# A change to a kernel

A Trainium2 kernel in Tile. Each change is traced through the code before it is run; then its result is given, and at the end why.

## The inputs

From the reference program:

~~~python
D_MODEL = 1024
BATCH = 1
SEQ = 256
DEPTH = 2
N_HEADS = 8
N_KV_HEADS = 2
HEAD_DIM = 64
Q_PER_KV = N_HEADS // N_KV_HEADS
ATTN_WIDTH = N_HEADS * HEAD_DIM
KV_WIDTH = N_KV_HEADS * HEAD_DIM
N_BRANCH = 3
CMP_LEN = 32
CMP_STRIDE = 16
CMP_HIDDEN = 128
SEL_LEN = 64
SEL_TOPK = 16
N_LOCAL_SEL = 2
WINDOW = 512
Q_BLOCK = 64
CONV_WIDTH = D_MODEL // 2
CONV_KERNEL = 31
MIX_WIDTH = ATTN_WIDTH + CONV_WIDTH
IN_WIDTH = ATTN_WIDTH + 6 * KV_WIDTH + N_HEADS * N_BRANCH + 2 * CONV_WIDTH
ROPE_THETA = 500000.0
ROPE_DIM = HEAD_DIM // 4
D_FF = 7 * D_MODEL // 2
N_EXPERTS = 8
TOP_K = 2
MOE_BLOCK = 128
EPS = 1e-6
GRID_W = 64
CTX_LEN = 256
N_MIXERS = 4
ROPE_THETA_2 = 10000.0
NEG_INF = -1e30
Q_BLOCK_2 = 128
D_FF_2 = -(-(8 * D_MODEL) // (3 * 256)) * 256
SWA_HEADS = D_MODEL // HEAD_DIM
SWA_KV_HEADS = 4
SWA_WINDOW = 128
NA_HEADS = D_MODEL // HEAD_DIM
NA_KH = 8
NA_KW = 16
NA_QCB = 16
NA_SLAB = 2 * NA_KW
POOL_WINDOWS = (2, 4, 8, 16)
POOL_GROUPS = len(POOL_WINDOWS)
def setup_inputs(seed=0):
    out = dict(first_inputs(seed))
    for name, value in second_inputs(seed + 1).items():
        if name != "x":
            out[name + "_2"] = value
    return out
def setup_inputs(seed=0):
    import zlib
    import numpy as np
    out = dict(_drawn_inputs(seed))
    spreads = {}
    factors = {'q_norm_g': 5.591,
     'k_norm_g': 4.055,
     'cmp_pos_k': 7.355,
     'conv_ln_b': 3.106,
     'b_ada_2': 6.117,
     'g_mix_2': 8.0,
     'g_ffn_2': 3.683,
     'swa_g_q_2': 8.0,
     'swa_g_k_2': 8.0,
     'swa_sink_2': 8.0,
     'na_g_q_2': 8.0,
     'na_g_k_2': 8.0,
     'na_rpb_2': 8.0}
    for name, (base, spread) in spreads.items():
        noise = np.random.default_rng([zlib.crc32(name.encode()), seed]).standard_normal(out[name].shape)
        drawn = base * np.exp(spread * noise) if base else spread * noise
        out[name] = jnp.asarray(drawn.astype(out[name].dtype))
    for name, factor in factors.items():
        out[name] = (out[name] * factor).astype(out[name].dtype)
    return out
~~~

## The kernel

This version passes the check below. Parts that the changes do not touch are left out, as marked.

~~~python
from contextlib import ExitStack
import math
import numpy as np
import concourse.bass as bass
import concourse.tile as tile
from concourse import mybir
F32 = mybir.dt.float32
F32R = mybir.dt.float32r
BF16 = mybir.dt.bfloat16
I32 = mybir.dt.int32
AF = mybir.ActivationFunctionType
OP = mybir.AluOpType
AX = mybir.AxisListType
PSUM = bass.MemoryType.PSUM
D = 1024
S = 256
HD = 64
EPS = 1e-6
# ... lines 19 to 23 left out
def _const_array():
    parts = []
    pos = 0
    def add(name, a):
        nonlocal pos
        a = np.asarray(a, np.float32).reshape(128, -1)
        CONST_COLS[name] = (pos, pos + a.shape[1])
        pos += a.shape[1]
# ... lines 32 to 50 left out
    add("flip", (p[None, :] == (p // 64 * 64 + 63 - p % 64)[:, None]).astype(np.float32))
# ... lines 52 to 70 left out
def bc(ap, shape):
    return ap.to_broadcast(shape)
class Net:
    def __init__(self, tc, ctx, a, out):
        self.tc = tc
        self.nc = tc.nc
        self.a = a
        self.out = out
        self.ctx = ctx
        P = lambda name, **kw: ctx.enter_context(tc.tile_pool(name=name, **kw))
        self.const = P("const", bufs=1)
        self.wp = P("weights", bufs=1)
        self.xp = P("resid", bufs=1)
        self.ps = P("psum", bufs=1, space=PSUM)
        self.small = P("small", bufs=3)
        self.dram = P("scratch", bufs=1, space=bass.MemoryType.DRAM)
    def acc(self, name="acc"):
        return self.ps.tile([128, 512], F32, tag="acc", bufs=4, name=name)
    def mm(self, name="mm", dt=F32):
        return self.ps.tile([128, 512], dt, tag="mm", bufs=4, name=name)
    def slab(self, src, nk, n, name="w"):
        nc = self.nc
        res = []
        for k0 in range(0, nk, 4):
            raw = self.wp.tile([128, 4, 512], F32, tag="raw", bufs=self.nraw, name=name + "_raw")
            kk = min(4, nk - k0)
            nc.sync.dma_start(raw[:, :kk, :n], src[k0 * 128:(k0 + kk) * 128, :].rearrange("(k p) n -> p k n", p=128))
            for i in range(0, kk, 2):
                hi = self.wp.tile([128, 2, 512], F32R, tag="whi", bufs=self.nhi, name=name + "_hi")
                lo = self.wp.tile([128, 2, 512], F32R, tag="wlo", bufs=self.nhi, name=name + "_lo")
                nc.scalar.activation(hi[:, :, :n], raw[:, i:i + 2, :n], AF.Copy)
                nc.vector.tensor_tensor(lo[:, :, :n], raw[:, i:i + 2, :n], hi[:, :, :n].bitcast(F32), op=OP.subtract)
                for k in range(2):
                    res.append((hi[:, k, :n], lo[:, k, :n]))
        return res
    def slab256(self, src, name="w"):
        nc = self.nc
        raw = self.wp.tile([128, 4, 512], F32, tag="raw", bufs=self.nraw, name=name + "_raw")
        r = raw.rearrange("p a (b n) -> p (a b) n", b=2)
        nc.sync.dma_start(r, src.rearrange("(k p) n -> p k n", p=128))
        res = []
        for i in range(2):
            hl = [self.wp.tile([128, 2, 512], F32R, tag=tag, bufs=self.nhi, name=name + tag) for tag in ("whi", "wlo")]
            self.split(hl[0], hl[1], raw[:, 2 * i:2 * i + 2])
            hi, lo = (y.rearrange("p a (b n) -> p (a b) n", b=2) for y in hl)
            res += [(hi[:, k], lo[:, k]) for k in range(4)]
        return res
    def mm3(self, out, lh, ll, rh, rl, start, stop, **kw):
        mm = self.nc.tensor.matmul
        mm(out, lh, rh, start=start, stop=False, **kw)
        mm(out, lh, rl, start=False, stop=False, **kw)
        mm(out, ll, rh, start=False, stop=stop, **kw)
    def split(self, hi, lo, src):
        self.nc.scalar.activation(hi, src, AF.Copy)
        self.nc.vector.tensor_tensor(lo, src, hi.bitcast(F32), op=OP.subtract)
    def setup(self):
        nc, a, const = self.nc, self.a, self.const
# ... lines 128 to 134 stand in the diff
        self.identr = const.tile([128, 128], F32R, name="identr")
        nc.vector.tensor_copy(self.identr, self.ident)
        self.flipr = const.tile([128, 128], F32R, name="flipr")
        nc.vector.tensor_copy(self.flipr, c["flip"])
        self.identb = const.tile([128, 128], BF16, name="identb")
        nc.vector.tensor_copy(self.identb, self.ident)
        self.x = self.xp.tile([128, 2, D], F32, name="x")
# ... lines 142 to 147 stand in the diff
        tmp = z[:, 0:384]
        nc.sync.dma_start(tmp, a["consts"][:, cw:])
        for i, nm in enumerate(("above", "below", "tri")):
            t = const.tile([128, 128], BF16, name=nm + "b")
            nc.vector.tensor_copy(t, tmp[:, i * 128:(i + 1) * 128])
            setattr(self, nm + "b", t)
        self.onesb = const.tile([128, 128], BF16, name="onesb")
        nc.vector.memset(self.onesb, 1.0)
        self.mean512 = const.tile([128, 128], F32, name="mean512")
        nc.vector.memset(self.mean512, 1.0 / 512)
        rows = z[:, 384:512]
        nc.vector.memset(rows, 0.0)
        r = 0
        self.col = {}
        self.col_at = {}
        self.cols = const.tile([128, 128], F32, name="cols")
        def add(key, src, n):
            nonlocal r
            nc.sync.dma_start(rows[r:r + n, :], src)
            self.col[key] = self.cols[:, r:r + n]
            self.col_at[key] = r
            r += n
        for l in range(2):
            for nm in ("conv_b", "conv_ln_g", "conv_ln_b"):
                add((nm, l), a[nm][l].rearrange("(k p) -> k p", p=128), 4)
        add("c", a["c_2"].rearrange("o (k p) -> (o k) p", p=128), 8)
        add("cc", a["c_ctx_2"].rearrange("(k p) -> k p", p=128), 8)
        for l in range(2):
            for nm in ("cmp_pos_k", "cmp_pos_v"):
                n = 16
                for h in range(2):
                    nc.sync.dma_start(rows[r:r + n, h * 64:(h + 1) * 64], a[nm][l][h * 16:(h + 1) * 16, :])
                self.col[(nm, l)] = self.cols[:, r:r + n]
                r += n
        add(("attn_norm_g", 1), a["attn_norm_g"][1].rearrange("(k p) -> k p", p=128), 8)
        add(("ffn_norm_g", 0), a["ffn_norm_g"][0].rearrange("(k p) -> k p", p=128), 8)
        assert r <= 128
        pt = self.mm()
        nc.tensor.transpose(pt[:, :128], rows, self.ident)
        nc.vector.tensor_copy(self.cols, pt[:, :128])
        cwr = z[:62, 512:1024]
        nc.sync.dma_start(cwr, a["conv_w"].rearrange("l k c -> (l k) c"))
        taps = z[:, 0:256].rearrange("p (l j k) -> p l j k", l=2, j=4)
        nc.gpsimd.memset(taps[:, :, :, 31:], 0.0)
        for j in range(4):
            pt = self.mm()
            nc.tensor.transpose(pt[:, :62], cwr[:, j * 128:(j + 1) * 128], self.ident[:62, :62])
            nc.vector.tensor_scalar(taps[:, :, j, :31], pt[:, :62].rearrange("p (l k) -> p l k", l=2), 0.5, None, op0=OP.mult)
        self.wcol = const.tile([128, 2, 4, 4, 8], F32, name="wcol")
        for q in range(4):
            for r in range(4):
                nc.vector.tensor_copy(self.wcol[32 * r:32 * r + 32, :, :, q, :].rearrange("p l j g -> p (l j) g"),
                                      taps[32 * q:32 * q + 32, :, :, r::4].rearrange("p l j g -> p (l j) g"))
        self.cin = self.dram.tile([2, 4, 128, 288], F32, name="cin")
        self.rope_tables(z[:, 1024:])
        self.ada_setup()
    def rope_tables(self, z):
        nc, a, const = self.nc, self.a, self.const
        pi = const.tile([128, 3], I32, name="pos_i")
        nc.vector.memset(pi, 0)
        pos = a["positions"]
        nc.sync.dma_start(pi[:, 0:2], pos.rearrange("o (t p) -> p (o t)", p=128))
        for h in range(2):
            nc.sync.dma_start(pi[15 * h:15 * h + 15, 2:3],
                                bass.AP(tensor=pos.tensor, offset=pos.offset + 31, ap=[[16, 15], [1, 1]]))
        pf = const.tile([128, 3], F32, name="pos_f")
        nc.vector.tensor_copy(pf, pi)
        z = z[:, :120].rearrange("p (i a f) -> p i a f", i=5, a=3)
        ang = z[:, 4]
        nc.vector.tensor_tensor(ang, bc(pf[:, :, None], [128, 3, 8]), bc(self.c["invf"][:, None, :], [128, 3, 8]),
                                op=OP.mult)
        self.rope1 = const.tile([128, 2, 3, 8], F32, name="rope1")
        two_pi = 2 * math.pi
        c1 = 6.28125
        c2 = float(np.float32(np.round((two_pi - c1) * 2 ** 21) / 2 ** 21))
        c3 = two_pi - c1 - c2
        magic = 1.5 * 2 ** 23
        for i, shift in ((0, 0.25), (1, 0.0)):
            n, r = z[:, 2 * i], z[:, 2 * i + 1]
            nc.vector.tensor_scalar(n, ang, 1 / two_pi, shift, op0=OP.mult, op1=OP.add)
            nc.vector.tensor_scalar(n, n, magic, None, op0=OP.add)
            nc.vector.tensor_scalar(n, n, magic, None, op0=OP.subtract)
            nc.vector.scalar_tensor_tensor(r, n, -c1, ang, op0=OP.mult, op1=OP.add)
            nc.vector.scalar_tensor_tensor(r, n, -c2, r, op0=OP.mult, op1=OP.add)
            nc.vector.scalar_tensor_tensor(r, n, -c3, r, op0=OP.mult, op1=OP.add)
            if i == 0:
                nc.vector.tensor_scalar(r, r, math.pi / 2, None, op0=OP.add)
# ... lines 235 to 245 stand in the diff
        e.tensor_tensor(t, r, r, op=OP.mult)
        e.tensor_tensor(t, t, v, op=OP.mult)
        if e is self.nc.vector:
            e.scalar_tensor_tensor(u, t, -10.0 / 3.0, t, op0=OP.add, op1=OP.mult)
            e.scalar_tensor_tensor(r, u, 5.0, r, op0=OP.add, op1=OP.mult)
            e.scalar_tensor_tensor(t, r, -27.0 / 1024.0, r, op0=OP.mult, op1=OP.mult)
            e.tensor_tensor(t, t, v, op=OP.mult)
            e.scalar_tensor_tensor(r, t, 0.5625, r, op0=OP.add, op1=OP.mult)
        else:
            e.tensor_scalar(u, t, 0.375, -1.25, op0=OP.mult, op1=OP.add)
            e.tensor_tensor(u, u, t, op=OP.mult)
            e.tensor_scalar(u, u, 1.875, None, op0=OP.add)
            e.tensor_tensor(r, r, u, op=OP.mult)
            e.tensor_tensor(t, r, r, op=OP.mult)
            e.tensor_tensor(t, t, v, op=OP.mult)
            e.tensor_scalar(t, t, -0.5, 1.5, op0=OP.mult, op1=OP.add)
            e.tensor_tensor(r, t, r, op=OP.mult)
    def row_rstd(self, x, pool):
        nc = self.nc
# ... lines 265 to 271 stand in the diff
            pool = pool or es.enter_context(self.tc.tile_pool(name="norm", bufs=1))
            for h, t0, a, b in srcs:
                xs = [pool.tile([128, D], F32, tag=tag, bufs=bufs, name="xs") for _ in range(2)]
# ... lines 275 to 281 stand in the diff
                    for i in range(2):
                        for t in range(2):
                            o = 256 * i + 128 * t
                            nc.tensor.transpose(pt[:, o:o + 128], xs[t][:, (k + i) * 128:(k + i + 1) * 128], self.ident)
                    dst = [z[:, k:k + 2, t0 * 128:t0 * 128 + 256] for z in (xh, xl)]
                    p2 = pt.rearrange("p (i t) -> p i t", i=2)
                    if b is None:
                        for i in range(2):
                            nc.scalar.activation(dst[0][:, i], p2[:, i], AF.Copy, scale=a[:, k + i:k + i + 1])
                            nc.vector.scalar_tensor_tensor(dst[1][:, i], p2[:, i], a[:, k + i:k + i + 1],
                                                           dst[0][:, i].bitcast(F32), op0=OP.mult, op1=OP.subtract)
                        continue
                    v = pool.tile([128, 2, 256], F32, tag="v", bufs=2, name="v")
                    for i in range(2):
                        if k % 4 == 0:
                            nc.scalar.activation(v[:, i], p2[:, i], AF.Identity, scale=a[:, k + i:k + i + 1],
                                                 bias=b[:, k + i:k + i + 1])
                        else:
                            nc.vector.tensor_scalar(v[:, i], p2[:, i], a[:, k + i:k + i + 1], b[:, k + i:k + i + 1],
                                                    op0=OP.mult, op1=OP.add)
                    self.split(dst[0], dst[1], v)
    def mcol(self, i, who, part):
        o = 48 * who + 8 * part
        return self.mcols[:, i, o:o + 8]
    def to_T(self, hi, lo, src, t, T=None):
        nc = self.nc
        for h in range(2):
            pt = self.mm("xt")
            for k in range(4):
                nc.tensor.transpose(pt[:, k * 128:(k + 1) * 128], src[:, (4 * h + k) * 128:(4 * h + k + 1) * 128],
                                    self.ident)
            v = pt.rearrange("p (k t) -> p k t", k=4)
            self.split(hi[:, 4 * h:4 * h + 4, t * 128:(t + 1) * 128], lo[:, 4 * h:4 * h + 4, t * 128:(t + 1) * 128], v)
    def brow(self, pool, src, n, tag, bufs=1, eng=None):
        t = pool.tile([128, n], F32, tag=tag, bufs=bufs, name=tag)
        (eng or self.nc.gpsimd).dma_start(t, bass.AP(tensor=src.tensor, offset=src.offset, ap=[[0, 128], [1, n]]))
        return t
    def head_rms(self, pool, v, gains, tag="hsq", bufs=1, eng="PP"):
        nc = self.nc
        H = v.shape[1]
        sq = pool.tile([128, H, HD], F32, tag=tag, bufs=bufs, name="hsq")
# ... lines 323 to 329 stand in the diff
            e[1].tensor_tensor(v[:, h0:h1], v[:, h0:h1], bc(g[:, None, :], [128, h1 - h0, HD]), op=OP.mult)
    def sigmoid_(self, out, x):
        nc = self.nc
        nc.scalar.activation(out, x, AF.Tanh, scale=0.5)
        nc.vector.tensor_scalar(out, out, 0.5, 0.5, op0=OP.mult, op1=OP.add)
    def mixer1(self, l):
        nc, a, tc = self.nc, self.a, self.tc
        P = 128
        x = self.x
        with ExitStack() as es:
            pool = es.enter_context(tc.tile_pool(name=f"mix{l}", bufs=1))
            if l == 0:
                g_row = self.brow(pool, a["attn_norm_g"][l], D, "s4", 3, nc.sync)
            xh = pool.tile([P, 8, S], F32R, tag="xh", name="xh")
            xl = pool.tile([P, 8, S], F32R, tag="xl", name="xl")
            w_in = a["w_in"][l]
            if l:
                self.norm_T(xh, xl, [(x, 0, self.col[("attn_norm_g", 1)], None)], pool, "s4", 3)
            for t in range(2 - 2 * l):
                r = self.row_rstd(x[:, t], pool)
                xs = pool.tile([P, D], F32, tag="s4", bufs=3, name="xs")
                nc.vector.scalar_tensor_tensor(xs, x[:, t], r, g_row, op0=OP.mult, op1=OP.mult)
                self.to_T(xh, xl, xs, t)
            mc = []
            pr = pool.tile([P, 2, 12, HD], F32, tag="pr", name="pr")
            cv = pool.tile([P, 2, 4, HD], F32, name="cv")
            v = pool.tile([P, 2, 2, 2, HD], F32, name="v")
            gt = pool.tile([P, 2, 24], F32, name="gates")
            w0 = self.slab(w_in[:, 512:1024], 8, 512, "wkv")
            for t, pt in enumerate(self.proj_tok(w0, xh, xl, range(2), 512)):
                nc.scalar.activation(cv[:, t].rearrange("p h d -> p (h d)"), pt[:, :256], AF.Copy)
                nc.vector.tensor_copy(pr[:, t, 8:10].rearrange("p h d -> p (h d)"), pt[:, 256:384])
                nc.vector.tensor_copy(v[:, t, 0].rearrange("p h d -> p (h d)"), pt[:, 384:512])
            if l == 0:
                self.setup2(pool.tile([P, 1152], F32, tag="rep2", bufs=1, name="setup"))
            qg = self.brow(pool, a["q_norm_g"][l], HD, "qg")
            kg = self.brow(pool, a["k_norm_g"][l].rearrange("b d -> (b d)"), 3 * HD, "kg")
            w0 = self.slab(w_in[:, 1024:1304], 8, 280, "wkw")
            for t, pt in enumerate(self.proj_tok(w0, xh, xl, range(2), 280)):
                nc.vector.tensor_copy(pr[:, t, 10:12].rearrange("p h d -> p (h d)"), pt[:, :128])
                nc.vector.tensor_copy(v[:, t, 1].rearrange("p h d -> p (h d)"), pt[:, 128:256])
                self.sigmoid_(gt[:, t], pt[:, 256:280])
            w0 = self.slab(w_in[:, 0:512], 8, 512, "wq")
            for t, pt in enumerate(self.proj_tok(w0, xh, xl, range(2), 512)):
                nc.scalar.activation(pr[:, t, 0:8].rearrange("p h d -> p (h d)"), pt, AF.Copy)
            fill = self.conv(l, pool, xh, xl, mc)
            def steps(i):
                for _ in range(self.pre[i]):
                    next(fill, None)
            kcT, vb = self.compress(l, pool, cv, kg)
            steps(0)
            qT = pool.tile([P, 8, S], F32R, name="qT")
            kT = pool.tile([P, 2, 2, 2, S], F32R, name="kT")
            for t in range(2):
                self.head_rms(pool, pr[:, t], [(0, 8, qg), (8, 10, kg[:, 64:128]), (10, 12, kg[:, 128:192])], "s4", 3)
                self.rope16(pool, pr[:, t], self.rope1[:, 0, t], self.rope1[:, 1, t], P)
                hl = pool.tile([P, 8, 2, HD], F32R, tag="s4", bufs=3, name="hl")
# ... lines 387 to 394 left out
                kl = pool.tile([P, 4, 2, 2, HD], F32R, tag="s4", bufs=3, name="kl")
# ... lines 396 to 434 left out
    def compressed(self, pool, qT, kcT, gt):
# ... lines 436 to 439 left out
        for t in range(2):
# ... lines 441 to 450 left out
            mx = self.small.tile([P, 8], F32, tag="cmx", name="cmx")
# ... lines 452 to 455 left out
            sm = self.small.tile([P, 8], F32, tag="csm", name="csm")
# ... lines 457 to 473 left out
    def rope16(self, pool, v, cos, sin, np_):
        nc = self.nc
        H = v.shape[1]
        t1 = pool.tile([128, H, 8], F32, tag="ra", bufs=1, name="ra")[:np_]
        t2 = pool.tile([128, H, 8], F32, tag="rb", bufs=1, name="rb")[:np_]
        cb = bc(cos[:np_, None, :], [np_, H, 8])
        sb = bc(sin[:np_, None, :], [np_, H, 8])
# ... lines 481 to 487 left out
    def attn1_head(self, pool, h, kv, qT, kT, gt):
        nc = self.nc
        P = 128
        mx = self.small.tile([P, 2, 2], F32, tag="amx", name="amx")
        sm = self.small.tile([P, 2, 2], F32, tag="asm", name="asm")
# ... lines 493 to 527 left out
    def compress(self, l, pool, cv, kg):
# ... lines 529 to 531 left out
        for t in range(2):
            pt = self.mm("cvt")
            for i in range(4):
                nc.tensor.transpose(pt[:HD, i * P:(i + 1) * P], cv[:, t, i], self.ident)
            src = pt[:HD].rearrange("p (a h n l) -> p a l h n", a=2, h=2, l=16)
            for i in range(2):
                dst = R[0:HD, i, :, :30].rearrange("p l (h n) -> p l h n", h=2)
                m = 8 if t == 0 else 7
                nc.vector.tensor_copy(dst[:, :, :, 8 * t:8 * t + m], src[:, i, :, :, :m])
                dst = R[HD:P, i, :, :30].rearrange("p l (h n) -> p l h n", h=2)
# ... lines 542 to 547 left out
        for i, nm in enumerate(("k", "v")):
            nc.vector.tensor_copy(R[:, i, :, 30:31], self.col[("cmp_pos_" + nm, l)][:, :, None])
            src = a["cmp_w1_" + nm][l].rearrange("(u k d) h -> u d k h", u=2, d=HD)
            for k0 in (0, 8):
                w1 = pool.tile([P, 8, P], F32, tag="cw1", bufs=3, name="cw1")
                for u in range(2):
                    nc.sync.dma_start(w1[u * HD:(u + 1) * HD], src[u][:, k0:k0 + 8])
                for k in range(8):
                    q = 32 * (k % 4)
                    nc.tensor.matmul(ph[q:q + 32, i * P:(i + 1) * P], R[:, i, k0 + k, :], w1[:, k, :], start=k0 + k < 4,
                                     stop=k0 + k >= 12, tile_position=(0, q))
        part = pool.tile([P, 256], F32, tag="sg", bufs=1, name="hidp")
        nc.vector.tensor_copy(part, ph[:, :256])
        ph = self.mm("hid2")
        for i in range(2):
            nc.tensor.matmul(ph[:, i * 32:(i + 1) * 32], part[:, i * P:(i + 1) * P], self.c["d32"], start=True, stop=True)
        w2 = pool.tile([P, 3, HD], F32, name="cw2")
        for i, nm in enumerate("kvv"):
            nc.sync.dma_start(w2[:, i], a["cmp_w2_" + nm][l])
        hv = ph[:, :64].rearrange("p (i n) -> p i n", i=2)
        pos = self.small.tile([P, 2], F32, tag="cpos", name="cpos")
        nc.vector.tensor_copy(pos, hv[:, :, 30])
        hx = pool.tile([P, 2, 30], F32, name="cmphx")
        nc.vector.tensor_tensor(hx, hv[:, :, :30], bc(pos[:, :, None], [P, 2, 30]), op=OP.add)
        t1 = pool.tile([P, 2, 30], F32, name="cmpt1")
        nc.vector.tensor_tensor(t1, hx, hx, op=OP.mult)
        nc.vector.tensor_scalar(t1, t1, 0.044715, 1.0, op0=OP.mult, op1=OP.add)
        nc.vector.tensor_tensor(t1, t1, hx, op=OP.mult)
        nc.scalar.activation(t1, t1, AF.Tanh, scale=math.sqrt(2.0 / math.pi))
        nc.vector.tensor_scalar(t1, t1, 0.5, 0.5, op0=OP.mult, op1=OP.add)
        nc.vector.tensor_tensor(hx, hx, t1, op=OP.mult)
        pk = self.mm("kc")
        nc.tensor.matmul(pk[:30, :HD], hx[:, 0], w2[:, 0], start=True, stop=True)
        kc = pool.tile([P, 1, HD], F32, name="kc")
        nc.vector.tensor_copy(kc[:30, 0], pk[:30, :HD])
        self.head_rms30(pool, kc, kg[:, 0:64])
        self.rope16(pool, kc[:30], self.rope1[:, 0, 2], self.rope1[:, 1, 2], 30)
        kl = pool.tile([P, 2, 2, HD], F32R, name="kcl")
        self.split(kl[:30, 0, 0], kl[:30, 1, 0], kc[:30, 0])
        nc.vector.tensor_copy(kl[:30, :, 1], kl[:30, :, 0].bitcast(F32))
        pt = self.mm("kct", F32R)
        for i in range(2):
            nc.tensor.transpose(pt[:, i * 32:i * 32 + 30], kl[:30, i].rearrange("p a d -> p (a d)"), self.identr[:30, :30])
        kcT = pool.tile([P, 2, 2, 16], F32R, name="kcT")
        nc.gpsimd.memset(kcT.bitcast(F32), 0.0)
        nc.vector.tensor_copy(kcT[:, :, :, :15], pt[:, :64].bitcast(F32).rearrange("p (i n) -> p i n", i=2)[:, :, :30]
                              .rearrange("p i (h n) -> p i h n", h=2))
        gr = pool.tile([P, 4, 2, 16], F32, name="gvr")
        nc.vector.memset(gr[:, :, :, 15:], 0.0)
        for kv in range(2):
            nc.vector.tensor_copy(gr[:, 2 * kv:2 * kv + 2, :, :15].rearrange("p c j n -> p (c j) n"),
                                  bc(hx[:, 1, None, kv * 15:(kv + 1) * 15], [P, 4, 15]))
        pv = self.mm("vc")
        nc.tensor.matmul(pv[:, :P], gr.rearrange("p c j n -> p (c j n)"), w2[:, 1:3].rearrange("p j d -> p (j d)"), start=True,
                         stop=True)
        vf = pool.tile([P, P], F32, name="vcf")
        nc.vector.tensor_tensor(vf, pv[:, :P], self.c["blockdiag"], op=OP.mult)
        return kcT, vf
    def head_rms30(self, pool, kc, g):
        nc = self.nc
# ... lines 608 to 614 stand in the diff
        P = 128
        rep = pool.tile([P, 4, 288], F32, tag=f"rep{1 + j % 2}", bufs=1, name="rep")
        d = self.cin[l, j]
        nc.gpsimd.dma_start(bass.AP(tensor=d.tensor, offset=d.offset, ap=[[288, 4], [4 * 288, 32], [1, 288]]), hp[:, j])
        nc.gpsimd.dma_start(rep.rearrange("p q x -> p (q x)")[:, :1148],
                            bass.AP(tensor=d.tensor, offset=d.offset, ap=[[1, 4], [4 * 288, 32], [1, 1148]]))
        ws = pool.tile([P, 32, 32], F32, tag="s4", bufs=3, name="ws")
        nc.vector.tensor_tensor(ws, bc(self.wcol[:, l, j].rearrange("p q g -> p (q g)")[:, :, None], [P, 32, 32]),
                                bc(self.c["d32"][:, None, :], [P, 32, 32]), op=OP.mult)
        pt = self.mm("cv")
        for g in range(8):
            for q in range(4):
                nc.tensor.matmul(pt[32 * q:32 * q + 32, :S], ws[:, 8 * q + g, :], rep[:, q, 4 * g:4 * g + S],
                                 start=g == 0, stop=g == 7, tile_position=(0, 32 * q))
        nc.scalar.activation(y[:, j], pt[:, :S], AF.Identity, bias=self.col[("conv_b", l)][:, j:j + 1])
    def conv(self, l, pool, xh, xl, parts):
        nc = self.nc
        P = 128
        w_in = self.a["w_in"][l]
        hp = pool.tile([P, 4, 288], F32, name="hpad")
        nc.gpsimd.memset(hp[:, :, :30], 0.0)
        nc.gpsimd.memset(hp[:, :, 286:], 0.0)
        y = pool.tile([P, 4, S], F32, tag="pr", name="cy")
        for j in range(4):
            if j % 2 == 0:
                wa, wg = (self.slab256(w_in[:, o + 128 * j:o + 128 * j + 256], "wu") for o in (1304, 1816))
            pt = self.acc("glu")
            for o, w in ((0, wa), (256, wg)):
                for k in range(8):
                    js = slice(j % 2 * P, j % 2 * P + P)
                    self.mm3w(pt[:, o:o + S], w[k][0][:, js], w[k][1][:, js], xh[:, k, :], xl[:, k, :], k == 0, k == 7)
            sg = pool.tile([P, S], F32, tag="sg", bufs=1, name="sg")
            nc.scalar.activation(sg, pt[:, 256:512], AF.Tanh, scale=0.5)
            nc.vector.scalar_tensor_tensor(hp[:, j, 30:286], sg, 1.0, pt[:, 0:256], op0=OP.add, op1=OP.mult)
            yield
            if j:
                self.conv_taps(l, pool, hp, y, j - 1)
                yield
        self.conv_taps(l, pool, hp, y, 3)
        yield
        pm = self.mm("cmean")
        for j in range(4):
            nc.tensor.matmul(pm[:, :S], self.mean512, y[:, j], start=j == 0, stop=j == 3)
        nc.vector.tensor_tensor(y, y, bc(pm[:, None, :S], [P, 4, S]), op=OP.subtract)
        sq = pool.tile([P, 4, S], F32, tag="s4", bufs=3, name="csq")
        nc.scalar.activation(sq, y, AF.Square)
        pv = self.mm("cvar")
        for j in range(4):
            nc.tensor.matmul(pv[:, :S], self.mean512, sq[:, j], start=j == 0, stop=j == 3)
        rs = pool.tile([P, 4, S], F32, tag="s4", bufs=3, name="crs")
        nc.vector.tensor_scalar(rs[:, 1], pv[:, :S], EPS, None, op0=OP.add)
        self.rsqrt(rs[:, 0], rs[:, 1], rs[:, 2], rs[:, 3], nc.vector)
        rs = rs[:, 0]
        nc.vector.tensor_tensor(y, y, bc(rs[:, None, :], [P, 4, S]), op=OP.mult)
        for j in range(4):
# ... lines 670 to 677 left out
    def ffn_in(self, xh, xl, wg, wu, T, hh, hl, pool):
        nc = self.nc
        P = 128
        nj = wg[0][0].shape[-1] // P
# ... lines 682 to 735 left out
    def moe(self):
# ... lines 737 to 740 left out
        with tc.tile_pool(name="moe", bufs=1) as pool:
            g_row = self.brow(pool, a["ffn_norm_g"][1], D, "s4", 3)
            th = pool.tile([P, 2, D], F32R, name="th")
            tl = pool.tile([P, 2, D], F32R, name="tl")
# ... lines 745 to 749 left out
            with tc.tile_pool(name="route", bufs=1) as rp:
                xh = rp.tile([P, 8, S], F32R, name="xh")
                xl = rp.tile([P, 8, S], F32R, name="xl")
                for t in range(2):
                    r = self.row_rstd(x[:, t], pool)
                    xs = pool.tile([P, D], F32, tag="s4", bufs=3, name="xs")
# ... lines 756 to 769 left out
    def overflow(self, th, tl, pos, gate, cnt):
# ... lines 771 to 776 left out
        with tc.If(most > P):
            with tc.tile_pool(name="over", bufs=1) as pool:
                no = pool.tile([P, 1], F32, name="no")
                nc.vector.memset(no, -1.0)
                with tc.For_i(0, NE, 1) as e:
# ... lines 782 to 810 left out
                    full = slice(0, D)
# ... lines 812 to 870 left out
        nc.vector.tensor_tensor(m64(eq), m64(eq), bc(self.c["before"][:, None, :], [P, 2, 64]), op=OP.mult)
# ... lines 872 to 898 left out
    def one_hot(self, oh, ohT, pos, e0):
        nc = self.nc
        P = 128
        n = pos.shape[2]
# ... lines 903 to 912 left out
    def experts(self, pool, th, tl, oh, ohT, gate):
# ... lines 914 to 955 left out
        def combine(e):
            yh = pool.tile([P, D], F32R, tag="yh", bufs=1, name="yh")
            yl = pool.tile([P, D], F32R, tag="yl", bufs=1, name="yl")
# ... lines 959 to 990 left out
    def ada_setup(self):
        nc, const = self.nc, self.const
        self.cond = const.tile([128, 8, 32], F32, name="cond")
        nc.gpsimd.memset(self.cond, 0.0)
        sg = const.tile([128, 16], F32, name="condsg")
# ... lines 996 to 1001 left out
        self.mod = self.dram.tile([2, 2, 6 * D], F32, name="mod")
        self.mcols = const.tile([128, 2, 96], F32, name="mcols")
        self.mparts = self.dram.tile([2, 4, 2, 6 * D], F32, name="mparts")
# ... lines 1005 to 1044 left out
    def mod_row(self, pool, i, who, part, tag, bufs):
        return self.brow(pool, self.mod[i, who, part * D:(part + 1) * D], D, tag, bufs)
# ... lines 1047 to 1053 left out
    def parts(self, pool, y, i):
        h, l = (pool.tile(y.shape, F32R, name=f"part{i}{c}") for c in "hl")
        for k in range(y.shape[1]):
            self.split(h[:, k], l[:, k], y[:, k])
        return h, l
    def proj_tok2(self, w, m, tiles, n):
        f = [(h[:, k], l[:, k]) for h, l in m for k in range(h.shape[1])]
# ... lines 1061 to 1127 left out
    def swa(self, hc):
# ... lines 1129 to 1131 left out
        with ExitStack() as es:
# ... lines 1133 to 1136 left out
            gq = self.brow(pool, a["swa_g_q_2"][0], HD, "gq")
            gk = self.brow(pool, a["swa_g_k_2"][0], HD, "gk")
# ... lines 1139 to 1142 left out
            kk = pool.tile([P, 4, 4, HD], F32, name="kk")
            v = pool.tile([P, 4, 4, HD], F32, name="v")
            self.all(self.proj256(self.slab256(wq[:, 1024:1280], "wk"), xh, xl, 4, kk))
            self.head_rms(pool, kk.rearrange("p t h d -> p (t h) d"), [(0, 16, gk)], eng="VV")
# ... lines 1147 to 1152 left out
            def queries():
                for g in range(4):
                    qr = main.tile([P, 4, 4, HD], F32, tag="qr", bufs=2, name="qr")
                    yield from self.proj256(self.slab256(wq[:, g * 256:(g + 1) * 256], "wq"), xh, xl, 4, qr)
                    self.head_rms(main, qr.rearrange("p t h d -> p (t h) d"), [(0, 16, gq)], eng="VP" if g else "VV")
# ... lines 1158 to 1170 left out
            def keys(g):
                kT = pool.tile([P, 2, 512], F32R, tag="kT", bufs=2, name="kT")
                kl = pool.tile([P, 4, 2, 2, HD], F32R, tag="kq", bufs=1, name="kl")
                self.split(kl[:, :, 0], kl[:, :, 1], bc(kk[:, :, g, None, :], [P, 4, 2, HD]))
# ... lines 1175 to 1180 left out
            def pair(g, c, kT, qr):
                ql = pool.tile([P, 4, 2, 2, HD], F32R, tag="kq", bufs=1, name="ql")
# ... lines 1183 to 1219 left out
    def swa_probs(self, pool, hg, ctx, q, kT, sink, nsink):
        nc = self.nc
        P = 128
        mx, sm, es = (self.small.tile([P, 2], F32, tag=f"a{i}", name=i) for i in ("mx", "sm", "es"))
# ... lines 1224 to 1250 left out
    def na(self, hc):
# ... lines 1252 to 1254 left out
        with ExitStack() as es:
# ... lines 1256 to 1259 left out
            gq = self.brow(pool, a["na_g_q_2"][0], HD, "gq")
            gk = self.brow(pool, a["na_g_k_2"][0], HD, "gk")
# ... lines 1262 to 1268 left out
            def projections():
                for g in range(4):
                    kr, qr, vr = (main.tile([P, n, 4, HD], F32, tag=nm, bufs=2, name=nm)
                                  for nm, n in (("kr", 4), ("qr", 2), ("vr", 4)))
                    for z, y, gain in ((1, kr, gk), (0, qr, gq)):
                        n = y.shape[1]
                        w = self.slab256(wq[:, z * 1024 + g * 256:z * 1024 + (g + 1) * 256], "wqk")
                        yield from self.proj256(w, xh, xl, n, y)
                        self.head_rms(main, y.rearrange("p t h d -> p (t h) d"), [(0, 4 * n, gain)], eng="VP" if g else "VV")
# ... lines 1278 to 1290 left out
            def pair(g, c, qr, kr, vr):
# ... lines 1292 to 1300 left out
                ql = pool.tile([P, 2, 2, 3, HD], F32R, tag="ql", bufs=1, name="ql")
# ... lines 1302 to 1304 left out
                for t in range(2):
                    pt = self.mm("qt", F32R)
                    for h in range(2):
                        f = ql[:, t, h].rearrange("p a d -> p (a d)")
                        for i in range(2):
                            nc.tensor.transpose(pt[:, (2 * h + i) * P:(2 * h + i + 1) * P], f[:, i * 64:i * 64 + 128],
                                                self.flipr)
                    nc.scalar.copy(qT[:, :, :, t * P:(t + 1) * P], pt.bitcast(F32).rearrange("p (h i t) -> p h i t", h=2, i=2))
                kT = pool.tile([P, 2, 512], F32R, tag="kT", bufs=2, name="kT")
                kl = pool.tile([P, 4, 2, 2, HD], F32R, tag="kl", bufs=1, name="kl")
# ... lines 1315 to 1322 left out
                def pv(p):
                    po = self.mm("po")[:, :256]
                    self.heads_pv(pool, po, lambda k, h: vr[:, k, 2 * c + h],
                                  [lambda t, k, y=y: y[t][:, P * k:P * k + P] for y in p], 4, self.c["flip"], True, True)
# ... lines 1327 to 1339 left out
    def na_probs(self, pool, q, kT, nb):
        nc = self.nc
        P = 128
        mx, sm = (self.small.tile([P, 2], F32, tag=f"a{i}", name=i) for i in ("mx", "sm"))
# ... lines 1344 to 1355 left out
        nc.vector.reciprocal(sm, sm)
        for t in range(2):
            nc.vector.tensor_scalar(p[t], p[t], sm[:, t:t + 1], None, op0=OP.mult)
        return p
    def ffn2(self, i, hc):
        nc, a, tc = self.nc, self.a, self.tc
        P = 128
        T = 512 if hc is not None else 256
        nt = T // P
        x = self.x
        with ExitStack() as es:
            pool = es.enter_context(tc.tile_pool(name=f"ffn2{i}x", bufs=1))
            xh = pool.tile([P, 8, T], F32R, name="xh")
            xl = pool.tile([P, 8, T], F32R, name="xl")
            self.norm_T(xh, xl, [(h, 2 * who, self.mcol(i, who, 4), self.mcol(i, who, 3)) for who, h in ((0, x), (1, hc))
                                 if h is not None])
            pool = es.enter_context(tc.tile_pool(name=f"ffn2{i}", bufs=1))
            wgu, wd = a["w_gate_up_2"][i], a["w_down_2"][i]
            y = pool.tile([P, nt, D], F32, name="y")
            cuts = [(c, min(512, DFF2 - c)) for c in range(0, DFF2, 512)]
            def down(s, c, n, hh, hl):
                for o in range(2):
                    w = self.slab(wd[c:c + n, o * 512:(o + 1) * 512], n // P, 512, "wd")
                    yield 1
                    for t, b in enumerate(self.proj_tok(w, hh, hl, range(nt), 512)):
                        ys = y[:, t, o * 512:(o + 1) * 512]
                        if s == 0:
                            nc.vector.tensor_copy(ys, b)
                        else:
                            nc.vector.tensor_tensor(ys, b, ys, op=OP.add)
            prev = None
            for s, (c, n) in enumerate(cuts):
                hh = pool.tile([P, 4, T], F32R, tag="hh", bufs=2, name="hh")
                hl = pool.tile([P, 4, T], F32R, tag="hl", bufs=2, name="hl")
                sg = self.slab(wgu[:, c:c + n], 8, n, "wg")
                yield 1
                su = self.slab(wgu[:, DFF2 + c:DFF2 + c + n], 8, n, "wu")
                yield 1
                self.ffn_in(xh, xl, sg, su, T, hh, hl, pool)
                if prev:
                    yield from down(*prev)
                prev = (s, c, n, hh, hl)
            yield from down(*prev)
            for who, h in ((0, x), (1, hc)):
                if h is None:
                    continue
                g = self.mod_row(pool, i, who, 5, "grow", 1)
                for t in range(2):
                    for o in range(2):
                        os = slice(o * 512, (o + 1) * 512)
                        self.gated_add(pool, h[:, t, os], y[:, 2 * who + t, os], g[:, os])
    @staticmethod
    def weave(main, filler):
        for n in main:
            for _ in range(n):
# ... lines 1411 to 1417 stand in the diff
    def run(self, stage=99, first=1):
        nc, a = self.nc, self.a
        self.nraw, self.nhi = 3, 5
        self.setup()
        if first > 1:
            with self.tc.tile_pool(name="setup", bufs=1) as pool:
                self.setup2(pool.tile([128, 1152], F32, name="setup"))
        for st in range(first, 9):
            if st > stage:
                break
            self.eng = nc.gpsimd if st in self.POOL else nc.vector
            if st == 1:
                self.weave(self.mixer1(0), iter(()))
            elif st == 2:
                with self.tc.tile_pool(name="ada0", bufs=1) as pool:
                    self.weave(self.ffn1(), self.ada(pool, 0, 3))
            elif st == 3:
                self.weave(self.mixer1(1), iter(()))
            elif st == 4:
                self.moe()
            elif st == 5:
                if first == 5:
                    with self.tc.tile_pool(name="ada", bufs=1) as pool:
                        self.weave(iter(()), self.ada(pool, 0))
                self.hc = self.ctx.enter_context(self.tc.tile_pool(name="ctxp", bufs=1)).tile([128, 2, D], F32, name="hc")
                nc.gpsimd.dma_start(self.hc, a["ctx_2"][0].rearrange("(t p) d -> p t d", p=128))
                self.swa(self.hc)
            elif st == 6:
                with self.tc.tile_pool(name="ada1", bufs=1) as pool:
                    self.weave(self.ffn2(0, self.hc), self.ada(pool, 1))
            elif st == 7:
                self.na(self.hc)
            elif st == 8:
                self.weave(self.ffn2(1, None), iter(()))
        ov = self.out[0].rearrange("(t p) d -> p t d", p=128)
        for t in range(2):
            nc.sync.dma_start(ov[:, t], self.x[:, t])
def body(tc, args, out, stage=99, first=1):
    with ExitStack() as ctx:
        Net(tc, ctx, args, out).run(stage, first)
_INS = ["x", "positions", "attn_norm_g", "ffn_norm_g", "w_in", "w_out", "q_norm_g", "k_norm_g", "cmp_pos_k", "cmp_w1_k",
        "cmp_w2_k", "cmp_pos_v", "cmp_w1_v", "cmp_w2_v", "conv_w", "conv_b", "conv_ln_g", "conv_ln_b", "ffn_w_gate",
        "ffn_w_up", "ffn_w_down", "moe_router", "moe_w_gate", "moe_w_up", "moe_w_down", "c_2", "ctx_2", "c_ctx_2",
        "w_ada_2", "b_ada_2", "g_mix_2", "g_ffn_2", "w_gate_up_2", "w_down_2", "swa_w_qkv_2", "swa_g_q_2",
        "swa_g_k_2", "swa_sink_2", "swa_w_o_2", "na_w_qkv_2", "na_g_q_2", "na_g_k_2", "na_rpb_2", "na_w_o_2"]
def kernel(**inputs):
    import concourse.bacc as bacc
    from concourse.bass_utils import run_bass_kernel_spmd
    nc = bacc.Bacc("TRN2", target_bir_lowering=False, num_devices=1)
    arrays, args = {}, {}
    for name in _INS + ["consts"]:
        v = np.ascontiguousarray(CONSTS if name == "consts" else inputs[name])
        arrays[f"in_{name}_dram"] = v
        args[name] = nc.dram_tensor(f"in_{name}_dram", v.shape, mybir.dt.from_np(v.dtype), kind="ExternalInput").ap()
    out = nc.dram_tensor("out_0_dram", (1, S, D), F32, kind="ExternalOutput").ap()
# ... lines 1473 to 1476 left out
~~~

## The check

Each version is built for the chip and then run in the instruction-level simulator with its race detector on. The run must end, and the outputs must be finite and agree with the reference within bounds. A version can fail by a data race, a semaphore race, a deadlock, NaN or inf, wrong values, a read of memory that it has not written, or a refusal by the build. The simulator fills memory that was never written with NaN and refuses most reads of bytes that still belong to an earlier tile. Tile gives a tile its slot at its first write; tiles of one tag take their slots in the order in which the code first writes them, while other ready work may be reordered; a deadlock over slots is found when the kernel is built.

## Change 1, to the kernel above

~~~diff
--- before.py
+++ after.py
@@ -128,7 +128,6 @@
         cw = CONST_COLS["above"][0]
         self.cst = const.tile([128, cw], F32, name="cst")
         nc.sync.dma_start(self.cst[:, :128], a["consts"][:, :128])
-        nc.sync.dma_start(self.cst[:, 128:], a["consts"][:, 128:cw])
         c = {k: self.cst[:, v[0]:v[1]] for k, v in CONST_COLS.items() if v[0] < cw}
         self.c = c
         self.ident = c["ident"]
@@ -142,6 +141,7 @@
         xv = a["x"][0].rearrange("(t p) d -> p t d", p=128)
         for t in range(2):
             nc.sync.dma_start(self.x[:, t], xv[:, t])
+        nc.sync.dma_start(self.cst[:, 128:], a["consts"][:, 128:cw])
     def setup2(self, z):
         nc, a, const = self.nc, self.a, self.const
         cw = CONST_COLS["above"][0]
@@ -235,11 +235,11 @@
             lim = 3.14159
             nc.vector.tensor_scalar(r, r, lim, -lim, op0=OP.min, op1=OP.max)
             nc.scalar.activation(self.rope1[:, i], r, AF.Sin)
-    def rstd_of(self, ss, shape, n, name="rstd"):
+    def rstd_of(self, ss, shape, n, eng, name="rstd"):
         r = self.small.tile(shape, F32, tag=f"rstd{shape[-1]}", name=name)
         v = self.small.tile(shape, F32, tag=f"var{shape[-1]}", name="var")
-        self.eng.tensor_scalar(v, ss, 1.0 / n, EPS, op0=OP.mult, op1=OP.add)
-        self.rsqrt(r, v, *(self.small.tile(shape, F32, tag=f"rs{i}{shape[-1]}", name="rst") for i in "tu"), self.eng)
+        eng.tensor_scalar(v, ss, 1.0 / n, EPS, op0=OP.mult, op1=OP.add)
+        self.rsqrt(r, v, *(self.small.tile(shape, F32, tag=f"rs{i}{shape[-1]}", name="rst") for i in "tu"), eng)
         return r
     def rsqrt(self, r, v, t, u, e):
         e.tensor_scalar(r.bitcast(I32), v.bitcast(I32), -0.5, float(0x5F3759DF), op0=OP.mult, op1=OP.add)
@@ -265,7 +265,7 @@
         sq = pool.tile([128, D], F32, tag="s4", bufs=3, name="sqj")
         ss = self.small.tile([128, 1], F32, name="ss")
         nc.scalar.activation(sq, x, AF.Square, accum_out=ss)
-        return self.rstd_of(ss, [128, 1], D)
+        return self.rstd_of(ss, [128, 1], D, nc.vector)
     def norm_T(self, xh, xl, srcs, pool=None, tag="xs", bufs=4):
         nc = self.nc
         with ExitStack() as es:
@@ -275,7 +275,7 @@
                 for t in range(2):
                     ss = self.small.tile([128, 1], F32, tag="ss", name="ss")
                     nc.scalar.activation(xs[t], h[:, t], AF.Square, accum_out=ss)
-                    r = self.rstd_of(ss, [128, 1], D)
+                    r = self.rstd_of(ss, [128, 1], D, nc.vector)
                     nc.vector.tensor_scalar(xs[t], h[:, t], r, None, op0=OP.mult)
                 for k in range(0, 8, 2):
                     pt = self.mm("xt")
@@ -323,7 +323,7 @@
         nc.scalar.activation(sq, v, AF.Square)
         ss = self.small.tile([128, H], F32, tag=f"hss{H}", name="hss")
         nc.vector.tensor_reduce(ss, sq, axis=AX.X, op=OP.add)
-        r = self.rstd_of(ss, [128, H], HD)
+        r = self.rstd_of(ss, [128, H], HD, self.eng)
         e = [nc.vector if c == "V" else nc.gpsimd for c in eng]
         e[0].tensor_tensor(v, v, bc(r[:, :, None], [128, H, HD]), op=OP.mult)
         for h0, h1, g in gains:
@@ -608,7 +608,7 @@
         sq = pool.tile([128, HD], F32, name="sq30")
         ss = self.small.tile([128, 1], F32, tag="ss30", name="ss30")
         nc.scalar.activation(sq[:30], kc[:30, 0], AF.Square, accum_out=ss[:30])
-        r = self.rstd_of(ss[:30], [30, 1], HD)
+        r = self.rstd_of(ss[:30], [30, 1], HD, self.eng)
         nc.vector.scalar_tensor_tensor(kc[:30, 0], kc[:30, 0], r, g[:30], op0=OP.mult, op1=OP.mult)
     def conv_taps(self, l, pool, hp, y, j):
         nc = self.nc
@@ -1411,7 +1411,7 @@
                 next(filler, None)
         for _ in filler:
             pass
-    POOL = (3,)
+    POOL = (1, 3)
     steps = (5, 2, 2, 0, 3, 2, 0, 0, 3, 2, 0, 0, 0, 0, 0, 0)
     pre, msteps = (0, 6, 0), (1, 1, 1, 1)
     nsteps = (7, 6, 6, 6, 6, 6, 0, 0)
~~~

### Trace

1. The diff, hunk by hunk.
   - Hunk 1, in `setup`, removes the DMA that fills `self.cst[:, 128:]` with `a["consts"][:, 128:cw]`. The tile `cst` is `[128, cw]` F32, pool `const`, bufs=1.
   - Hunk 2 puts the same DMA back as the last statement of `setup`, after the two loads of `self.x`.
   - Hunk 3 gives `rstd_of` a parameter `eng` before `name`. The tags `rstd{n}`, `var{n}`, `rst{n}`-style ones in `small` and the shapes stay.
   - Hunks 4 and 5: `row_rstd` and `norm_T` pass `nc.vector`, shape `[128, 1]`.
   - Hunks 6 and 7: `head_rms` (`[128, H]`) and `head_rms30` (`[30, 1]`) pass `self.eng`.
   - Hunk 8: `POOL = (3,)` becomes `(1, 3)`, so `self.eng` is `nc.gpsimd` in stage 1 also.

2. Statement order in the new `setup`. Joining the hunk lines with the printed lines between them gives the following:
   - allocate `cst`
   - DMA into `cst[:, :128]`
   - build `c` and set `self.ident = c["ident"]`
   - `tensor_copy(self.identr, self.ident)`
   - `tensor_copy(self.flipr, c["flip"])`
   - `tensor_copy(self.identb, self.ident)`
   - allocate `self.x` and load `self.x[:, 0]` and `self.x[:, 1]`
   - DMA into `cst[:, 128:]`

   Every line of this stretch is printed, so no other write of `cst` sits between the first DMA and the `flipr` copy.

3. Which columns does `c["flip"]` name? `_const_array` adds it as a comparison of `p[None, :]` with a column vector. The copy into `flipr`, a `[128, 128]` tile, confirms a width of 128. Both `ident` and `flip` are in `c`, so both start below `cw`. Each entry gets its own range through `pos += a.shape[1]`, so the two 128-wide blocks are disjoint. The order of the adds is left out, yet the first DMA brings only columns 0 to 127. At most one of two disjoint 128-wide blocks can lie in that range. If `ident` is at 0:128, `flip` lies wholly at 128 or above. Any other placement leaves `ident` at least partly uncovered, and that block is read by `identr` one statement earlier. Under every placement, one of these copies reads columns that nothing has yet written.

4. Could the later DMA be ordered before the copy by the scheduler? Dependencies are recorded from the access history as the instructions are traced. When `tensor_copy(self.flipr, c["flip"])` is traced, the only writer of `cst` is the DMA to `[:, :128]`. The DMA to `[:, 128:]` comes later and overlaps the bytes that the copy read, so it is recorded as a write after a read. It must wait for the copy. Reordering of ready work cannot reverse that edge. The copy therefore always meets bytes that this kernel has not written, and no race is involved because the pair is ordered, only the wrong way round.

5. Might an earlier tile have put data there? `cst` comes from `const`, bufs=1, and is allocated near the start of `setup`, which is the first thing `run` does after setting `nraw` and `nhi`. Nothing printed has used that SBUF space before. The bytes are in the never-written state, which the simulator fills with NaN. The `flipr` copy takes in 128 × 128 such values, and `flipr` is never rewritten in the printed lines. It is the right operand of the `nc.tensor.transpose` in `na`'s `pair`, so the damage would also reach stage 7.

6. Readers of the other constants. `c["d32"]`, `c["invf"]`, `c["blockdiag"]`, and the `c["flip"]` used directly in `na` are all read in `setup2`, `mixer1` or later. `setup2` is called inside `mixer1(0)`, or after `setup()` when `first > 1`. Those reads follow the moved DMA in trace order and get an ordinary read-after-write wait. Only `flipr` (or the ident copies under the other layout) is caught.

7. Is `eng` bound correctly in hunks 3 to 7? The four shown callers each pass a fourth positional argument: `rstd_of(ss, [128, 1], D, nc.vector)` twice, `rstd_of(ss, [128, H], HD, self.eng)` and `rstd_of(ss[:30], [30, 1], HD, self.eng)`. The defaulted `name` keeps its value. Any caller in the omitted lines cannot be judged. `self.eng` is set in the stage loop before `mixer1` runs, and `setup` calls no norm.

8. Are stage 1's new GpSimd instructions legal? `ss`, `v`, `r`, `t` and `u` all come from `self.small`, which is SBUF. The Trainium skill, "PSUM — Partial Sum Buffer", bars GpSimd from PSUM only, and none of these operands is there. In `rsqrt` the `else` branch uses only `tensor_scalar` and `tensor_tensor`; the first line, with its `bitcast(I32)`, is common to both. For H=12 in `head_rms`, `r` is written by GpSimd. `e[0]` under `"PP"` is GpSimd as well, and both halves keep the same partitions. In `head_rms30` a Vector op reads the GpSimd result as a scalar, across engines, with a tracked dependency on `r`. This is the same code path stage 3 takes through `mixer1(1)`. The GpSimd branch has two iterations: a higher-order step with 0.375, -1.25 and 1.875, then the -0.5 and 1.5 Newton step. It converges on the same value, so the numbers move only in rounding.

9. Slots. `small` has bufs=3, and the tags and their write order are as before. `row_rstd` and `norm_T` move from GpSimd to Vector in stage 3, which changes no allocation. Nothing here forms a cycle over slots.

10. Weighing. The engine change closes on the SBUF placement of every operand together with the fact that stage 3 already takes this same code path, with the same ops, on GpSimd. The moved DMA does not close. The copy into `flipr` precedes, in trace order, the only write to the columns it reads, and the recorded dependency then holds that write back. This is certain on every schedule and is met near the very start of the kernel. NaN in `flipr` would be the consequence, but the forecast names the cause met first: a read of `cst` columns never written.

Verdict before the run: it reads memory that it has not written, or goes out of bounds (chance of passing: 2 in 100).

### Result

The version read memory that it had not written, or went out of bounds.

~~~text
RuntimeError: Attempt to read data for sbuf tensor cst_72 (id: 6) accessed memory that's uninitialized
~~~

## Trying a fix

Step 3 found it: `cst_72` in the message is the tile `cst`, and the read is the `flipr` copy of `c["flip"]`, traced before the moved load of columns 128 onward. Making `flipr` after that load keeps `self.x` loading first, as the change wants.

~~~diff
--- before.py
+++ after.py
@@ -134,6 +134,4 @@
         self.identr = const.tile([128, 128], F32R, name="identr")
         nc.vector.tensor_copy(self.identr, self.ident)
-        self.flipr = const.tile([128, 128], F32R, name="flipr")
-        nc.vector.tensor_copy(self.flipr, c["flip"])
         self.identb = const.tile([128, 128], BF16, name="identb")
         nc.vector.tensor_copy(self.identb, self.ident)
@@ -143,4 +141,6 @@
             nc.sync.dma_start(self.x[:, t], xv[:, t])
         nc.sync.dma_start(self.cst[:, 128:], a["consts"][:, 128:cw])
+        self.flipr = const.tile([128, 128], F32R, name="flipr")
+        nc.vector.tensor_copy(self.flipr, c["flip"])
     def setup2(self, z):
         nc, a, const = self.nc, self.a, self.const
~~~

The copy now follows the load in the trace, so it waits for the written columns; `ident` likely fills columns 0 to 127, which the earlier copies read. `flipr` keeps its size and its one slot in `const`, so the space total is unchanged. The remaining risk is the GpSimd `rsqrt` path in stage 1, which this fault hid: its rounding differs slightly, but stage 3 already used that path. A pass is likely. Chance of passing: 90 in 100.

The patched version passed the check.

The run confirms that the copy into `flipr` was the faulting read and that nothing behind it fails the check with `POOL = (1, 3)`; the patched version was not run on a chip. The patch cures the fault and keeps the whole change. It gives up only the early `flipr` copy, which now waits for the later load. That `ident` fills columns 0 to 127 was marked only as likely; the pass settles it, because the copies into `identr` and `identb` still stand before the load of the other columns.

## Why change 1 failed

Tile takes its waits from the order of traced accesses: a load traced after a copy that reads its bytes waits behind that copy, and does not feed it. Before the change, the load stood ahead of the copy, which gave a read-after-write wait. A chip would be harmed too (not run): `flipr` would take whatever SBUF held, and the transposes in `na` use it as their right operand.

The trace in hindsight. The forecast was right. Step 3 decided it, and step 4 added that the later DMA must wait for the copy. Step 8 says "The GpSimd branch has two iterations" with "-0.5 and 1.5" as the second: recounted, that holds; its claim "It converges on the same value" was asserted there, and the printed constants bear it out: in exact arithmetic the Vector branch's first step gives 8/3 of the GpSimd one's, and its second step takes that factor back. The recount of the four callers in step 7 also holds. One detail is wrong: step 1 writes a tag as `rst{n}` where the code has `rs{i}{shape[-1]}` (`rst` is the name). Another has no support in the printed lines: step 9 has `row_rstd` move to Vector in stage 3, though the printed loop `for t in range(2 - 2 * l)` does not call it there when `l` is 1. Step 7 left callers in omitted lines open; the patched version keeps the new `eng` parameter and `POOL = (1, 3)`, which settles those doubts for this check. The position of `flip` rested on left-out lines, but the argument did not need it.

To carry over. When a change moves one part of a split load later, list every named slice of that tile and check that each reader, early dtype copies included, still comes after the load of its own columns.
